# Splitting the one-hot construction of the gates stage between DVE, ScalarE and GpSimd, with the iota row held in PSUM and the first two expert gathers issued in that stage

A Trainium2 kernel in raw Bass, reviewed for correctness before it was run.

## The reference

~~~python
import math
import jax, jax.numpy as jnp
from jax import lax
import numpy as np
D_MODEL = 1024
BATCH = 1
SEQ = 256
DEPTH = 2
CTX_LEN = 256
GRID_W = 64
EPS = 1e-6
SSM_WIDTH = 512
SSM_GROUP = 16
SSM_GROUPS = SSM_WIDTH // SSM_GROUP
SSM_STATE = 64
DT_MIN = 0.001
DT_MAX = 0.1
RET_WIDTH = 512
RET_HEADS = 4
RET_HEAD_DIM = RET_WIDTH // RET_HEADS
RET_CHUNK = 128
ROPE_BASE = 10000.0
PEER_HEADS = 8
PEER_NKEYS = 128
PEER_EXPERTS = PEER_NKEYS * PEER_NKEYS
PEER_DKEY = 128
PEER_TOPK = 16
PEER_BLOCK = 128
IN_COLS = SSM_WIDTH + 4 * RET_WIDTH + 2 * D_MODEL
IN_SPLITS = (SSM_WIDTH, SSM_WIDTH + RET_WIDTH, SSM_WIDTH + 2 * RET_WIDTH,
             SSM_WIDTH + 3 * RET_WIDTH, SSM_WIDTH + 4 * RET_WIDTH,
             SSM_WIDTH + 4 * RET_WIDTH + D_MODEL)
kernel_name = "hybrid_s5_retention_peer_diffusion_trunk"
def _rmsnorm(x, g):
    xf = x.astype(jnp.float32)
    y = xf * lax.rsqrt(jnp.mean(xf * xf, axis=-1, keepdims=True) + EPS)
    return (y * g.astype(jnp.float32)).astype(x.dtype)
def _modulate(h, shift, scale):
    return h * (1.0 + scale) + shift
def _s5_discretise(lam_re, lam_im, log_dt):
    lam = lax.complex(lam_re.astype(jnp.float32), lam_im.astype(jnp.float32))
    dt = jnp.exp(log_dt.astype(jnp.float32))[:, None]
    lam_bar = jnp.exp(lam * dt)
    b_fac = (lam_bar - 1.0) / lam
    return lam_bar, b_fac
def _ssm_combine(e1, e2):
    a1, b1 = e1
    a2, b2 = e2
    return a1 * a2, a2 * b1 + b2
def _s5_scan(bu, lam_bar, b_fac, h0):
    b = bu * b_fac
    if h0 is not None:
        b = b.at[:, 0].add(lam_bar * h0)
    a = jnp.broadcast_to(lam_bar, b.shape)
    _, h = lax.associative_scan(_ssm_combine, (a, b), axis=1)
    return h
def _s5(u, uc, B_re, B_im, C_re, C_im, d_skip, lam_re_f, lam_im_f, log_dt_f,
        lam_re_b, lam_im_b, log_dt_b, with_ctx_out):
    f32 = jnp.float32
    b_in = lax.complex(B_re.astype(f32), B_im.astype(f32))
    c_out = lax.complex(C_re.astype(f32), C_im.astype(f32))
    d = d_skip.astype(f32).reshape(SSM_GROUPS, SSM_GROUP)
    def grouped(t):
        return t.astype(f32).reshape(t.shape[0], t.shape[1], SSM_GROUPS, SSM_GROUP)
    def drive(tg):
        return jnp.einsum('blgi,gpi->blgp', tg.astype(jnp.complex64), b_in)
    def readout(h, tg):
        y = jnp.einsum('blgp,gip->blgi', h, c_out).real + d * tg
        return y.reshape(y.shape[0], y.shape[1], SSM_WIDTH)
    fwd = _s5_discretise(lam_re_f, lam_im_f, log_dt_f)
    bwd = _s5_discretise(lam_re_b, lam_im_b, log_dt_b)
    flip = lambda t: jnp.flip(t, axis=1)
    ug, ucg = grouped(u), grouped(uc)
    bu, bu_c = drive(ug), drive(ucg)
    hc_f = _s5_scan(bu_c, *fwd, None)
    hc_b = flip(_s5_scan(flip(bu_c), *bwd, None))
    h_f = _s5_scan(bu, *fwd, hc_f[:, -1])
    h_b = flip(_s5_scan(flip(bu), *bwd, hc_b[:, 0]))
    y = readout(h_f + h_b, ug)
    yc = readout(hc_f + hc_b, ucg) if with_ctx_out else None
    return y, yc
def _rotate(t, cos, sin):
    t1, t2 = jnp.split(t, 2, axis=-1)
    return jnp.concatenate([t1 * cos - t2 * sin, t1 * sin + t2 * cos], axis=-1)
def _rope2d(t, cos_r, sin_r, cos_c, sin_c):
    tf = t.astype(jnp.float32)
    tr, tc = jnp.split(tf, 2, axis=-1)
    out = jnp.concatenate([_rotate(tr, cos_r, sin_r), _rotate(tc, cos_c, sin_c)], axis=-1)
    return out.astype(t.dtype)
def _heads(t):
    nb, l, _ = t.shape
    return t.reshape(nb, l, RET_HEADS, RET_HEAD_DIM).transpose(0, 2, 1, 3)
def _retention_dir(q, k, v, log_gamma, state0, strict, with_out):
    f32 = jnp.float32
    nb, nh, l, dh = q.shape
    nc = l // RET_CHUNK
    blk = lambda t: t.astype(f32).reshape(nb, nh, nc, RET_CHUNK, dh)
    qb, kb, vb = blk(q), blk(k), blk(v)
    pos = jnp.arange(RET_CHUNK, dtype=f32)
    lg = log_gamma[:, None]
    k_decay = jnp.exp((RET_CHUNK - 1.0 - pos)[None] * lg)
    kv = jnp.einsum('bhncd,bhnce,hc->bhnde', kb, vb, k_decay)
    chunk_decay = jnp.exp(RET_CHUNK * log_gamma)[None, :, None, None]
    def step(s, kv_n):
        return chunk_decay * s + kv_n, s
    final, s_before = lax.scan(step, state0, jnp.moveaxis(kv, 2, 0))
    if not with_out:
        return None, final
    s_before = jnp.moveaxis(s_before, 0, 2)
    diff = pos[:, None] - pos[None, :]
    mask = diff > 0 if strict else diff >= 0
    dmat = jnp.where(mask[None], jnp.exp(jnp.where(mask, diff, 0.0)[None] * log_gamma[:, None, None]), 0.0)
    scores = jnp.einsum('bhncd,bhnmd->bhncm', qb, kb) * dmat[None, :, None]
    inner = jnp.einsum('bhncm,bhnme->bhnce', scores, vb)
    q_decay = jnp.exp((pos + 1.0)[None] * lg)
    cross = jnp.einsum('bhncd,bhnde,hc->bhnce', qb, s_before, q_decay)
    return (inner + cross).reshape(nb, nh, l, dh), final
def _retention(q, k, v, qc, kc, vc, lg_f, lg_b, with_ctx_out):
    nb, nh, _, dh = q.shape
    zero = jnp.zeros((nb, nh, dh, dh), jnp.float32)
    flip = lambda t: jnp.flip(t, axis=2)
    oc_f, sc_f = _retention_dir(qc, kc, vc, lg_f, zero, False, with_ctx_out)
    oc_b, sc_b = _retention_dir(flip(qc), flip(kc), flip(vc), lg_b, zero, True, with_ctx_out)
    o_f, _ = _retention_dir(q, k, v, lg_f, sc_f, False, True)
    o_b, _ = _retention_dir(flip(q), flip(k), flip(v), lg_b, sc_b, True, True)
    o = o_f + flip(o_b)
    oc = oc_f + flip(oc_b) if with_ctx_out else None
    return o, oc
def _ret_out(o, g):
    nb, nh, l, dh = o.shape
    of = o.transpose(0, 2, 1, 3)
    of = of * lax.rsqrt(jnp.mean(of * of, axis=-1, keepdims=True) + EPS)
    return of.reshape(nb, l, nh * dh).astype(g.dtype) * jax.nn.silu(g)
def _merge(y_s, y_r, gate_s, gate_r, w_ssm_glu, w_ret_up, w_out):
    a, b = jnp.split(jax.nn.gelu(y_s) @ w_ssm_glu, 2, axis=-1)
    ys = a * jax.nn.sigmoid(b)
    yr = y_r @ w_ret_up
    m = jax.nn.sigmoid(gate_s) * ys + jax.nn.sigmoid(gate_r) * yr
    return m @ w_out
def _mixer(h, hc, rope, w_in, B_re, B_im, C_re, C_im, d_skip, lam_re_f, lam_im_f, log_dt_f,
           lam_re_b, lam_im_b, log_dt_b, w_ssm_glu, ret_decay_f, ret_decay_b, w_ret_up, w_out,
           with_ctx_out):
    u, q, k, v, g, gs, gr = jnp.split(h @ w_in, IN_SPLITS, axis=-1)
    uc, qc, kc, vc, gc, gsc, grc = jnp.split(hc @ w_in, IN_SPLITS, axis=-1)
    ys, ysc = _s5(u, uc, B_re, B_im, C_re, C_im, d_skip, lam_re_f, lam_im_f, log_dt_f,
                  lam_re_b, lam_im_b, log_dt_b, with_ctx_out)
    k_scale = RET_HEAD_DIM ** -0.5
    q_h = _rope2d(_heads(q), *rope)
    k_h = _rope2d(_heads(k), *rope) * k_scale
    qc_h, kc_h = _heads(qc), _heads(kc) * k_scale
    lg_f = -jnp.exp(ret_decay_f.astype(jnp.float32))
    lg_b = -jnp.exp(ret_decay_b.astype(jnp.float32))
    o, oc = _retention(q_h, k_h, _heads(v), qc_h, kc_h, _heads(vc), lg_f, lg_b, with_ctx_out)
    y = _merge(ys.astype(h.dtype), _ret_out(o, g), gs, gr, w_ssm_glu, w_ret_up, w_out)
    if not with_ctx_out:
        return y, None
    yc = _merge(ysc.astype(hc.dtype), _ret_out(oc, gc), gsc, grc, w_ssm_glu, w_ret_up, w_out)
    return y, yc
def _peer(h, w_q, sub_keys, expert_u, expert_v):
    shape = h.shape
    tokens = h.reshape(-1, D_MODEL)
    n_blocks = tokens.shape[0] // PEER_BLOCK
    half = PEER_DKEY // 2
    def block(tb):
        t = tb.shape[0]
        qr = (tb @ w_q).reshape(t, PEER_HEADS, 2, half)
        s = jnp.einsum('thsk,hsnk->thsn', qr, sub_keys).astype(jnp.float32)
        top_s, top_i = lax.top_k(s, PEER_TOPK)
        cand_s = top_s[:, :, 0, :, None] + top_s[:, :, 1, None, :]
        cand_i = top_i[:, :, 0, :, None] * PEER_NKEYS + top_i[:, :, 1, None, :]
        best_s, best_j = lax.top_k(cand_s.reshape(t, PEER_HEADS, PEER_TOPK * PEER_TOPK), PEER_TOPK)
        idx = jnp.take_along_axis(cand_i.reshape(t, PEER_HEADS, PEER_TOPK * PEER_TOPK), best_j, axis=-1)
        gate = jax.nn.softmax(best_s, axis=-1)
        act = jax.nn.gelu(jnp.einsum('td,thkd->thk', tb, expert_u[idx]).astype(jnp.float32),
                          approximate=False)
        w = (gate * act).astype(tb.dtype)
        return jnp.einsum('thk,thkd->td', w, expert_v[idx])
    out = lax.map(block, tokens.reshape(n_blocks, PEER_BLOCK, D_MODEL))
    return out.reshape(shape)
def setup_inputs(seed: int = 0) -> dict:
    key = jax.random.key(seed)
    ks = iter(jax.random.split(key, 40))
    nrm = lambda shape, s: jax.random.normal(next(ks), shape, jnp.float32) * s
    G, P, I, H = SSM_GROUPS, SSM_STATE, SSM_GROUP, RET_HEADS
    lam_im0 = math.pi * jnp.arange(P, dtype=jnp.float32)
    ret0 = jnp.log(-jnp.log(1.0 - 2.0 ** (-5.0 - jnp.arange(H, dtype=jnp.float32))))
    log_dt = lambda: jax.random.uniform(next(ks), (DEPTH, G), jnp.float32,
                                        math.log(DT_MIN), math.log(DT_MAX))
    return {
        "x": nrm((BATCH, SEQ, D_MODEL), 1.0),
        "c": nrm((BATCH, D_MODEL), 1.0),
        "ctx": nrm((BATCH, CTX_LEN, D_MODEL), 1.0),
        "c_ctx": nrm((D_MODEL,), 1.0),
        "w_mod": nrm((DEPTH, D_MODEL, 6 * D_MODEL), 0.5 * D_MODEL ** -0.5),
        "b_mod": nrm((DEPTH, 6 * D_MODEL), 0.02),
        "norm1_g": 1.0 + nrm((DEPTH, D_MODEL), 0.02),
        "norm2_g": 1.0 + nrm((DEPTH, D_MODEL), 0.02),
        "w_in": nrm((DEPTH, D_MODEL, IN_COLS), D_MODEL ** -0.5),
        "ssm_B_re": nrm((DEPTH, G, P, I), (2.0 * I) ** -0.5),
        "ssm_B_im": nrm((DEPTH, G, P, I), (2.0 * I) ** -0.5),
        "ssm_C_re": nrm((DEPTH, G, I, P), 0.5),
        "ssm_C_im": nrm((DEPTH, G, I, P), 0.5),
        "ssm_D": nrm((DEPTH, SSM_WIDTH), 1.0),
        "ssm_lam_re_f": -0.5 + nrm((DEPTH, G, P), 0.01),
        "ssm_lam_im_f": lam_im0 + nrm((DEPTH, G, P), 0.01),
        "ssm_log_dt_f": log_dt(),
        "ssm_lam_re_b": -0.5 + nrm((DEPTH, G, P), 0.01),
        "ssm_lam_im_b": lam_im0 + nrm((DEPTH, G, P), 0.01),
        "ssm_log_dt_b": log_dt(),
        "w_ssm_glu": nrm((DEPTH, SSM_WIDTH, 2 * D_MODEL), SSM_WIDTH ** -0.5),
        "ret_decay_f": ret0 + nrm((DEPTH, H), 0.05),
        "ret_decay_b": ret0 + nrm((DEPTH, H), 0.05),
        "w_ret_up": nrm((DEPTH, RET_WIDTH, D_MODEL), RET_WIDTH ** -0.5),
        "w_out": nrm((DEPTH, D_MODEL, D_MODEL), D_MODEL ** -0.5),
        "peer_w_q": nrm((DEPTH, D_MODEL, PEER_HEADS * PEER_DKEY), D_MODEL ** -0.5),
        "peer_sub_keys": nrm((DEPTH, PEER_HEADS, 2, PEER_NKEYS, PEER_DKEY // 2), (PEER_DKEY // 2) ** -0.5),
        "peer_u": nrm((DEPTH, PEER_EXPERTS, D_MODEL), D_MODEL ** -0.5),
        "peer_v": nrm((DEPTH, PEER_EXPERTS, D_MODEL), 0.5),
        "final_norm_g": 1.0 + nrm((D_MODEL,), 0.02),
    }
def reference(x, c, ctx, c_ctx, w_mod, b_mod, norm1_g, norm2_g, w_in, ssm_B_re, ssm_B_im,
              ssm_C_re, ssm_C_im, ssm_D, ssm_lam_re_f, ssm_lam_im_f, ssm_log_dt_f,
              ssm_lam_re_b, ssm_lam_im_b, ssm_log_dt_b, w_ssm_glu, ret_decay_f, ret_decay_b,
              w_ret_up, w_out, peer_w_q, peer_sub_keys, peer_u, peer_v, final_norm_g):
    seq = x.shape[1]
    rows = seq // GRID_W
    row_ids = jnp.repeat(jnp.arange(rows, dtype=jnp.float32), GRID_W)
    col_ids = jnp.tile(jnp.arange(GRID_W, dtype=jnp.float32), rows)
    n_freq = RET_HEAD_DIM // 4
    freqs = ROPE_BASE ** (-jnp.arange(n_freq, dtype=jnp.float32) / n_freq)
    ang_r = row_ids[:, None] * freqs[None]
    ang_c = col_ids[:, None] * freqs[None]
    rope = (jnp.cos(ang_r), jnp.sin(ang_r), jnp.cos(ang_c), jnp.sin(ang_c))
    xc = ctx
    for i in range(DEPTH):
        last = i == DEPTH - 1
        mod = jax.nn.silu(c) @ w_mod[i] + b_mod[i]
        mod_c = jax.nn.silu(c_ctx) @ w_mod[i] + b_mod[i]
        sh1, sc1, g1, sh2, sc2, g2 = jnp.split(mod[:, None, :], 6, axis=-1)
        sh1c, sc1c, g1c, sh2c, sc2c, g2c = jnp.split(mod_c, 6, axis=-1)
        h = _modulate(_rmsnorm(x, norm1_g[i]), sh1, sc1)
        hc = _modulate(_rmsnorm(xc, norm1_g[i]), sh1c, sc1c)
        y, yc = _mixer(h, hc, rope, w_in[i], ssm_B_re[i], ssm_B_im[i], ssm_C_re[i], ssm_C_im[i],
                       ssm_D[i], ssm_lam_re_f[i], ssm_lam_im_f[i], ssm_log_dt_f[i],
                       ssm_lam_re_b[i], ssm_lam_im_b[i], ssm_log_dt_b[i], w_ssm_glu[i],
                       ret_decay_f[i], ret_decay_b[i], w_ret_up[i], w_out[i], not last)
        x = x + g1 * y
        h2 = _modulate(_rmsnorm(x, norm2_g[i]), sh2, sc2)
        x = x + g2 * _peer(h2, peer_w_q[i], peer_sub_keys[i], peer_u[i], peer_v[i])
        if not last:
            xc = xc + g1c * yc
            hc2 = _modulate(_rmsnorm(xc, norm2_g[i]), sh2c, sc2c)
            xc = xc + g2c * _peer(hc2, peer_w_q[i], peer_sub_keys[i], peer_u[i], peer_v[i])
    return _rmsnorm(x, final_norm_g)
_drawn_inputs = setup_inputs
def setup_inputs(seed=0):
    import zlib
    import numpy as np
    out = dict(_drawn_inputs(seed))
    spreads = {}
    factors = {'norm1_g': 4.664,
     'norm2_g': 3.085,
     'ssm_lam_re_f': 8.0,
     'ssm_lam_re_b': 8.0,
     'final_norm_g': 2.933}
    for name, (base, spread) in spreads.items():
        noise = np.random.default_rng([zlib.crc32(name.encode()), seed]).standard_normal(out[name].shape)
        drawn = base * np.exp(spread * noise) if base else spread * noise
        out[name] = __import__('jax').numpy.asarray(drawn.astype(out[name].dtype))
    for name, factor in factors.items():
        out[name] = (out[name] * factor).astype(out[name].dtype)
    return out
~~~

## The kernel before

This version passed the check below.

Parts that the change does not touch are left out, as marked.

~~~python
import math
from contextlib import ExitStack
import concourse.bass as bass
import numpy as np
from concourse import mybir
P = 128
DM = 1024
KD = DM // P
CTX, SEQ = 256, 256
TL = CTX + SEQ
DEPTH = 2
SSM = 512
NT = 16
CT = SSM // P
RH = 4
GRID_W = 64
EPS = 1e-6
NH, NK, TOPK = 8, 128, 16
CANDS = TOPK + (TOPK - 1) * TOPK // 2
HALF = 64
RING = 4
SLOT = 2048
MOD_UNITS = 24
FRONT_UNITS = 6
DIST_UNIT = 1
S5_ITER = 4
MERGE_UNITS, OUT_UNITS, WQ_UNITS = 8, 4, 4
# ... lines 28 to 31 left out
ALU = mybir.AluOpType
ACT = mybir.ActivationFunctionType
AX_X = mybir.AxisListType.X
C_ID, C_ONES_D, C_ONES_H, C_IOTA, C_PERM, C_I16, C_EPS, C_HPI = 0, 128, 256, 384, 512, 640, 656, 657
C_SEL = 658
C_POW, C_DIAG = 660, 677
C_N = 693
NG, T8 = 32, 8
NC = TL // T8
M_T, M_COS, M_SIN, M_N = 0, NC, NC + SEQ, NC + 2 * SEQ
N_BMOD, N_G, N_FG, N_LAM, N_DEC, N_D, N_C = 0, 96, 128, 136, 328, 344, 360
N_N = 376
# ... lines 44 to 47 left out
TWO_PI_IN = 6.283185
S_LR, S_RHO, S_RHI, S_RLO, S_BR, S_BI = range(6)
S_DT, S_TH, S_T0, S_T1, S_T2, S_COS, S_SIN, S_K, S_R = range(6, 15)
LANES = DEPTH * NG
B_FRE, B_FIM, B_BRE, B_BIM, B_RE, B_IM, B_CRE, B_CIM = range(8)
STAGES = [("mod", 0, 0)]
# ... lines 54 to 59 left out
def next_mod(stage):
    return {("route", 0, 1): 0, ("route", 0, 0): 1}.get(stage)
def dense_tokens(l):
    return 384 if l < DEPTH - 1 else 256
def units_of(stage):
# ... lines 65 to 72 left out
BASE = first_units()
# ... lines 74 to 81 left out
def units_before(st):
    return NK * passes_done(st)
def groups_before(st):
    return sum(dense_tokens(s[1]) // 4 for s in STAGES[:STAGES.index(st)] if s[0] == "gates")
NEAR, BACK = NK // 2, 16
def spills_before(st):
    return sum(dense_tokens(s[1]) // 8 for s in STAGES[:STAGES.index(st)] if s[0] == "gates" and s[1] < DEPTH - 1)
def routes_by(l):
    return 2 if l < DEPTH - 1 else 3
def norms_before(st):
# ... lines 92 to 108 left out
def build_program(nc, a, until=None):
    stages = STAGES if until is None else STAGES[:until]
    ctx = ExitStack()
    with ctx:
        def sb(name, shape, dt=F32, on=ctx):
            return on.enter_context(nc.sbuf_tensor(name, shape, dt))
        def sem(name):
            return ctx.enter_context(nc.semaphore(name))
# ... lines 117 to 248 left out
        ps = ctx.enter_context(nc.psum_tensor("ps", [P, 8, 512], F32))
# ... lines 250 to 252 left out
        mcst_in = sem("mcst_in")
        x_held = sem("x_held")
        x_low_back, x_half_back, x_back = sem("x_low_back"), sem("x_half_back"), sem("x_back")
        stored = sem("stored")
# ... lines 257 to 263 left out
            sem("k_ps"), sem("k_copied"), sem("kbar_ready"), sem("k_out"), sem("m_in"))
        u2_ps, u2_copied, s_ps, s_taken, hx_ready = (
            sem("u2_ps"), sem("u2_copied"), sem("s_ps"), sem("s_taken"), sem("hx_ready"))
        yn_ps, yn_ready, yt_ps = sem("yn_ps"), sem("yn_ready"), sem("yt_ps")
        sq_ready, mean_ready, std_ready, h_ready = sem("sq_ready"), sem("mean_ready"), sem("std_ready"), sem("h_ready")
        h_scaled = sem("h_scaled")
        proj_out = sem("proj_out")
        phase_ready, table_ready = sem("phase_ready"), sem("table_ready")
        eq_ready, eq_times = sem("eq_ready"), sem("eq_times")
        rope_ps, roped = sem("rope_ps"), sem("roped")
        decay_arg, decay_ready = sem("decay_arg"), sem("decay_ready")
        score_ps, sd_ready, o_ps, o_copied = sem("score_ps"), sem("sd_ready"), sem("o_ps"), sem("o_copied")
        osq_ready, omean_ready, ostd_ready, yr_ready, ys_ready = (
            sem("osq_ready"), sem("omean_ready"), sem("ostd_ready"), sem("yr_ready"), sem("ys_ready"))
        gates_on, sg_ready, m_ready, x_ready = sem("gates_on"), sem("sg_ready"), sem("m_ready"), sem("x_ready")
        qr_ready, score_out, score_ready = sem("qr_ready"), sem("score_out"), sem("score_ready")
        exp_in, exp_out, pick_ready, pick_ps, pick_col = (
            sem("exp_in"), sem("exp_out"), sem("pick_ready"), sem("pick_ps"), sem("pick_col"))
        hot_eq, hot_times = sem("hot_eq"), sem("hot_times")
        hot_ready, gate_ps, gate_ready = sem("hot_ready"), sem("gate_ps"), sem("gate_ready")
        uhi_ready, ulo_ready, vhi_ready, vlo_ready = sem("uhi_ready"), sem("ulo_ready"), sem("vhi_ready"), sem("vlo_ready")
        a_ready, act_ready, w_ready, y_ready, y_col = (
            sem("a_ready"), sem("act_ready"), sem("w_ready"), sem("y_ready"), sem("y_col"))
        gidx_ready, dot_ready, gw_ready, acc_done = sem("gidx_ready"), sem("dot_ready"), sem("gw_ready"), sem("acc_done")
        acc_zero = sem("acc_zero")
        gate_back = sem("gate_back")
        spill_out = [sem(f"spill_out{b}") for b in range(2)]
        gather_in = [sem(f"gather_in{b}") for b in range(2)]
        y_copied, a_copied, sum_ready = sem("y_copied"), sem("a_copied"), sem("sum_ready")
        fin_ready = sem("fin_ready")
        ident = cst[:, C_ID:C_ID + P]
        iota = cst[:, C_IOTA:C_IOTA + P]
        eps = cst[:, C_EPS:C_EPS + 1]
        def sp_(k):
            return s5p[:, k, :] if k < 6 else s5w[:, k - 6, :]
        def bc_part(u, n, w=1):
            return ring[:, u % RING, n * P:(n + w) * P]
# ... lines 301 to 308 left out
        CREDIT = {s.name: n for s, n in ((mod_row, 4), (gate_ready, 4), (gate_ps, 4), (w_ready, 2))}
        def count(eng, s, n):
            eng.wait_ge(s, n + CREDIT[s.name])
        def layer_width(l):
            return (0, TL) if l < DEPTH - 1 else (CTX, TL)
        def peer_tiles(l):
            if l < DEPTH - 1:
                return h2a, idxA, gateA, actA, whA, wlA
            return h2b, idxB, gateB, actB, whB, wlB
        def gather_arrived(eng, slot, i):
            eng.wait_ge(gather_in[slot % 2], i * 32 + 16 * (slot // 2 + 1))
        block = ctx.enter_context(nc.Block())
        @block.sync
        def _(sp):
# ... lines 323 to 325 left out
            def load(u, src, i=None, per=0):
# ... lines 327 to 333 left out
                sp.dma_start(ring[:, u % RING, 0:w], src).then_inc(unit_in[u % RING], 16)
            def stream(u, src, count):
                head = RING if u < RING else 0
                for k in range(head):
                    load(u + k, src[k])
                turns_ = (count - head) // RING
                with sp.Fori(0, turns_) as i:
                    for k in range(RING):
                        load(u + head + k, src[bass.ds(i * RING + (head + k), 1)].rearrange("o p n -> (o p) n"), i, RING)
            for st in stages:
# ... lines 344 to 380 left out
                elif kind == "route":
# ... lines 382 to 386 left out
                    if half is not None:
                        stream(u + WQ_UNITS, a["w_mod"][l + 1, MOD_UNITS // 2 * half:MOD_UNITS // 2 * (half + 1)], MOD_UNITS // 2)
                elif kind == "gates" and l < DEPTH - 1:
                    gb, e = groups_before(st), BASE[("experts", l, 0)]
                    for k in range(RING):
                        load(e + k, a["experts"][l, k])
                    with sp.Fori(0, dense_tokens(l) // 16) as i:
                        for b in range(2):
                            count(sp, gate_ready, i * 4 + (gb + 2 * b + 2))
                            sp.dma_start(a["gate_scratch"][bass.ds(i * 2 + b, 1)].rearrange("o p n t -> (o p) n t"),
                                         spill[:, b, :, :]).then_inc(spill_out[b], 16)
                elif kind == "experts" and l < DEPTH - 1:
                    back = a["gate_scratch"].rearrange("m p n t -> p m n t")
                    def turns(first, n):
                        with sp.Fori(0, n) as i:
                            for k in range(RING):
                                load(u + first + k, a["experts"][l, bass.ds(i * RING + (first + k), 1)].rearrange(
                                    "o p n -> (o p) n"), i, RING)
                    for b in range(NEAR // BACK):
                        turns(RING + BACK * b, BACK // RING)
                        s_ = slice(BACK * b, BACK * (b + 1))
                        for parity in range(2):
                            sp.wait_ge(spill_out[parity], 8 * spills_before(st))
                        count(sp, w_ready, units_before(st) + BACK * (b + 1))
                        sp.dma_start(gateA[:, :, s_, :], back[:, :, s_, :]).then_inc(gate_back, 16)
                    turns(RING + NEAR, (NK - NEAR) // RING - 1)
                elif kind == "experts":
                    stream(u, a["experts"][l], NK)
                elif kind == "final":
                    sp.wait_ge(fin_ready, KD)
                    sp.dma_start(a["out"], fout[:, :, :]).then_inc(stored, 16)
                    sp.wait_ge(stored, 16)
        @block.gpsimd
        def _(pool):
            for st in stages:
                kind, l, h = st
                if kind == "route":
                    p = passes_before(st)
                    if p + 1 == routes_by(l):
                        pool.wait_ge(h_ready, KD * (norms_before(("norm2", l, h)) + 1))
                        pool.dma_start(a["x_scratch"], xT[:, :, :]).then_inc(x_held, 16)
                    for tb in range(2):
                        pool.wait_ge(eq_ready, 2 * p + tb + 1)
                        e4 = eq[:, tb, 0, :, :].rearrange("p (h k) a -> p h k a", h=NH)
                        t4 = topf[:, tb, 0::2, :].unsqueeze(2).to_broadcast([P, NH, TOPK, TOPK])
                        pool.tensor_tensor(e4, e4, t4, ALU.mult).then_inc(eq_times, 1)
                elif kind == "experts":
                    if l < DEPTH - 1:
                        pool.wait_ge(gidx_ready, 1)
                        pool.wait_ge(pick_col, 2)
                        for k in range(NK):
                            if k >= 2:
                                pool.wait_ge(acc_done, k - 1)
                            pool.indirect_dma_start(gbuf[:, k % 2, :], None, a["expert_rows"],
                                                    bass.IndirectOffsetOnAxis(gidx[:, k:k + 1], 0)
                                                    ).then_inc(gather_in[k % 2], 16)
                    lo_, up_ = slice(0, KD // 2), slice(KD // 2, KD)
                    mine, other = slice(CTX, TL), slice(0, CTX)
                    pool.wait_ge(a_ready, units_before(st) + NK)
                    pool.dma_start(xT[:, lo_, :], a["x_scratch"][:, lo_, :]).then_inc(x_low_back, 16)
                    pool.wait_ge(y_ready, l + 1)
                    pool.dma_start(xT[:, up_, mine], a["x_scratch"][:, up_, mine]).then_inc(x_half_back, 16)
                    pool.dma_start(xT[:, up_, other], a["x_scratch"][:, up_, other]).then_inc(x_back, 16)
        @block.tensor
        def _(pe):
            pe.wait_ge(const_in, 48)
            def mm(out, w, x, start, stop, **k):
                return pe.matmul(out, w, x, start=start, stop=stop, **k)
            def norm_mean(st, sqb, w):
                n = norms_before(st)
                for k in range(KD):
                    pe.wait_ge(sq_ready, KD * n + k + 1)
                    last = mm(ps[:, 7, 0:w], cst[:, C_ONES_D:C_ONES_D + P], sqb[:, k, :], k == 0, k == KD - 1)
                last.then_inc(mean_ready, 1)
            def mod_rows(u, l, first, n, bank, cond):
                with pe.Fori(0, n // RING) as i:
                    for k in range(RING):
                        v = u + k
                        arrived(pe, v, i, RING)
                        count(pe, mod_row, i * RING + (l * MOD_UNITS + first + k - 3))
                        w = slot(v, KD, 256)
                        for half in range(2):
# ... lines 469 to 472 left out
                        last.then_inc(used[v % RING], 1)
            def mod_columns(l, s0, s1, row, bank):
                count(pe, mod_row, l * MOD_UNITS + MOD_UNITS // 6 * s1)
                for c in range(s0 * KD, s1 * KD):
                    last = mm(ps[:, bank, 2 * c:2 * c + 2], row[:, c * P:(c + 1) * P], cst[:, C_SEL:C_SEL + 2], True, True)
                last.then_inc(mod_col, 1)
            for st in stages:
# ... lines 480 to 719 left out
                        pe.wait_ge(cond_ready, 2 + half)
                        mod_rows(u + WQ_UNITS, l + 1, MOD_UNITS // 2 * half, MOD_UNITS // 2, 4, cond1)
                        mod_columns(l + 1, 3 * half, 3 * half + 3, mrow1, 2)
                    pe.wait_ge(pick_ready, p + 1)
                    for tb in range(2 if h else 1):
                        for k in range(3):
                            last = pe.transpose(ps[:, tb, k * P:(k + 1) * P], pick[:, tb, k, :], ident)
                    if not h:
                        for c in range(KD):
                            last = pe.transpose(ps[:, 4 + c // 4, (c % 4) * P:(c % 4) * P + P], h2T[:, c, P:2 * P], ident)
                    last.then_inc(pick_ps, 1)
                elif kind == "gates":
                    gb = groups_before(st)
                    with pe.Fori(0, dense_tokens(l) // 16) as i:
                        for g in range(4):
                            count(pe, gate_ready, i * 4 + (gb + g - 3))
                            pe.wait_ge(hot_ready, i * 4 + (gb + g + 1))
                            pe.wait_ge(hot_times, i * 4 + (gb + g + 1))
                            for t in range(4):
                                last = mm(ps[:, 4 + g, t * P:(t + 1) * P], hot[:, g, 0, t, :], hot[:, g, 1, t, :], True, True)
                            last.then_inc(gate_ps, 1)
                elif kind == "experts":
                    ub, tiles = units_before(st), dense_tokens(l) // P
                    h2, _, _, _, wh, wl = peer_tiles(l)
                    count(pe, gate_ready, groups_before(st))
                    pe.wait_ge(pick_col, routes_by(l))
                    for b in range(2 * tiles):
                        mm(ps[:, b, :], zeros[:, :], cst[:, 0:512], True, False)
                    def up(k, i):
                        v = u + k
                        pe.wait_ge(ulo_ready, i * RING + (ub + k + 1))
                        hi, lo_ = ehi[:, k % 2, :], elo[:, v % RING, 0:DM]
                        for c in range(KD):
                            s_ = slice(c * P, (c + 1) * P)
                            if l:
                                mm(ps[:, 4 + k % 4, :], hi[:, s_], h2[:, c, :, :].rearrange("p s t -> p (s t)"), c == 0, False)
                                last = mm(ps[:, 4 + k % 4, 0:256], lo_[:, s_], h2[:, c, 0, :], False, c == KD - 1)
# ... lines 757 to 762 left out
                    def down(k, i):
                        v = u + k
                        pe.wait_ge(vlo_ready, i * RING + (ub + k + 1))
                        count(pe, w_ready, i * RING + (ub + k + 1))
                        hi, lo_ = ehi[:, 2 + k % 2, :], elo[:, v % RING, DM:2 * DM]
                        for tb in range(tiles):
# ... lines 769 to 792 left out
                    else:
                        pe.wait_ge(y_copied, 3)
                        pe.wait_ge(acc_done, NK)
                        for d in range(KD):
                            s_ = slice(d * P, (d + 1) * P)
# ... lines 798 to 801 left out
        def _(act):
# ... lines 803 to 807 left out
            def stddev(st, rs, w):
                n = norms_before(st)
                act.wait_ge(mean_ready, n + 1)
                act.activation(rs[:, 0:w], ps[:, 7, 0:w], ACT.Sqrt, bias=eps).then_inc(std_ready, 1)
            def shifted(st, dst, w, lo, row):
                n = norms_before(st)
                for k in range(KD):
# ... lines 815 to 820 left out
            def filled(cond, n):
                act.wait_ge(cond_zero, n)
                act.activation(cond[:, :, 0:2], par[:, N_C:N_C + 16].rearrange("p (k b) -> p k b", b=2), ACT.Copy
                               ).then_inc(cond_ready, 1)
            def mod_rows(u, row, first, n, bank):
                with act.Fori(0, n // RING) as i:
                    for k in range(RING):
                        unit_used(act, u + k, i, RING)
                        act.activation(row[:, bass.ds(i * (256 * RING) + 256 * (first + k), 256)],
                                       ps[:, bank + k, 0:256], ACT.Copy).then_inc(mod_row, 1)
            for st in stages:
                kind, l, h = st
# ... lines 833 to 862 left out
                elif kind == "front":
# ... lines 864 to 869 left out
                    for k in range(FRONT_UNITS):
# ... lines 871 to 879 left out
                        else:
                            dst, src = kT[:, 2 * k - 8:2 * k - 6, :], ps[:, b:b + 2, :]
                        act.activation(dst, src, ACT.Copy).then_inc(proj_out, 1)
                elif kind == "s5":
                    lo, hi = layer_width(l)
# ... lines 885 to 895 left out
                    def weights_out(i, c):
                        n = 4 * l + i
                        act.wait_ge(w_ps, 2 * n + c + 1)
                        act.activation(wk[:, c, :, :].rearrange("p g x -> p (g x)"),
                                       ps[:, 4:6, :].rearrange("p b x -> p (b x)"), ACT.Copy).then_inc(w_copied, 1)
                    def taps_out(i):
                        n = 4 * l + i
                        act.wait_ge(k_ps, n + 1)
                        act.wait_ge(k_out, 16 * n)
                        src = ps[:, 6, :].rearrange("p (g x) -> p g x", g=2)[:, :, 0:240]
                        act.activation(kbar[:, :, :], src, ACT.Copy).then_inc(k_copied, 1)
                    def chunks_out(i):
                        n = 4 * l + i
# ... lines 909 to 919 left out
                    def columns_out(i):
                        n = 4 * l + i
                        act.wait_ge(yt_ps, n + 1)
                        act.activation(uT[:, i, :].rearrange("p (c t) -> p c t", t=T8),
                                       ps[:, 7, :].rearrange("p (t c) -> p c t", t=T8), ACT.Copy).then_inc(ys_ready, 1)
                    def side_out(k, i):
                        unit_used(act, u + 4 * i + 1 + k)
                        b = 2 * (k % 2)
                        act.activation(pj[:, 6 * i + 2 * k:6 * i + 2 * k + 2, lo:hi], ps[:, b:b + 2, 0:w_],
                                       ACT.Copy).then_inc(proj_out, 1)
                    chunks_out(0)
                    weights_out(0, 0)
# ... lines 932 to 951 left out
                elif kind == "ret":
# ... lines 953 to 961 left out
                    for hd in range(RH):
                        act.wait_ge(o_ps, l * RH + hd + 1)
                        act.activation(oT[:, hd, lo:hi], ps[:, 6 + hd % 2, lo:hi], ACT.Copy).then_inc(o_copied, 1)
                    act.wait_ge(o_copied, RH * (l + 1))
                    act.activation(osq[:, :, lo:hi], oT[:, :, lo:hi], ACT.Square).then_inc(osq_ready, 1)
# ... lines 967 to 979 left out
                elif kind == "route":
                    p = passes_before(st)
                    def scores_out(k):
                        act.wait_ge(score_out, WQ_UNITS * p + k + 1)
                        b = 2 + 2 * (k % 2)
                        act.activation(sc[:, :, 4 * k:4 * k + 4, :].rearrange("p t a n -> p t (a n)"), ps[:, b:b + 2, :],
                                       ACT.Copy).then_inc(score_ready, 1)
                    for k in range(WQ_UNITS):
                        unit_used(act, u + k)
                        act.activation(qrT[:, 2 * k:2 * k + 2, :],
                                       ps[:, k % 2, :].rearrange("p (a b) -> p a b", a=2), ACT.Copy).then_inc(qr_ready, 1)
                        if k:
                            scores_out(k - 1)
# ... lines 993 to 999 left out
                    act.wait_ge(pick_ps, p + 1)
                    idxT = peer_tiles(l)[1]
                    if h:
                        act.activation(idxT[:, :, 0:256].rearrange("p k (b t) -> p b k t", b=2),
                                       ps[:, 0:2, 0:3 * P].rearrange("p b (k t) -> p b k t", k=3), ACT.Copy
                                       ).then_inc(pick_col, 1)
                    else:
                        act.activation(h2n[:, :], ps[:, 4:6, :].rearrange("p b d -> p (b d)"), ACT.Copy)
                        act.activation(idxT[:, :, 256:384], ps[:, 0, 0:3 * P].rearrange("p (k t) -> p k t", k=3), ACT.Copy
                                       ).then_inc(pick_col, 1)
                elif kind == "gates":
                    gb, ng = groups_before(st), dense_tokens(l) // 4
                    _, idxT, gate, _, _, _ = peer_tiles(l)
                    def columns(n):
                        count(act, gate_ps, gb + n + 2)
                        b, m = 4 + n % 4, n // 2
                        src = ps[:, b:b + 2, :].rearrange("p b (t n) -> p n b t", n=NK)
                        if l:
                            dst = gate[:, :, 4 * n:4 * n + 8].rearrange("p n (b t) -> p n b t", b=2)
                            act.activation(dst, src, ACT.Copy).then_inc(gate_ready, 2)
                        else:
                            near, far = gate[:, m, :, :], spill[:, m % 2, :, :]
                            act.activation(near.rearrange("p n (b t) -> p n b t", b=2), src[:, 0:NEAR, :, :], ACT.Copy)
                            if m >= 2:
                                act.wait_ge(spill_out[m % 2], 16 * (m // 2))
                            act.activation(far.rearrange("p n (b t) -> p n b t", b=2), src[:, NEAR:NK, :, :], ACT.Copy
                                           ).then_inc(gate_ready, 2)
                    for n in range(ng):
                        act.wait_ge(hot_eq, gb + n + 1)
                        for t in range(3):
                            k = 4 * n + t
                            o = hot[:, n % 4, 1, t, :]
                            last = act.activation(o, o, ACT.Copy, scale=idxT[:, 2, k:k + 1])
                        last.then_inc(hot_times, 1)
                        if n % 2 and n > 2:
                            columns(n - 3)
                    columns(ng - 2)
                elif kind == "experts":
                    ub = units_before(st)
                    actT = peer_tiles(l)[3]
                    def u_high(k, i):
                        arrived(act, u + k, i, RING)
                        if k >= 2 or not isinstance(i, int):
                            act.wait_ge(a_ready, i * RING + (ub + k - 1))
                        act.activation(ehi[:, k % 2, :], ring[:, (u + k) % RING, 0:DM], ACT.Copy).then_inc(uhi_ready, 1)
                    act.wait_ge(x_held, 16 * (l + 1))
                    u_high(0, 0)
                    u_high(1, 0)
# ... lines 1048 to 1050 left out
                    def gathered(k, i):
                        act.wait_ge(dot_ready, i * RING + (k + 1))
                        at = bass.ds(i * RING + k, 1)
                        own.link(act.activation(ga[:, at], ga[:, at], ACT.Gelu))
                        act.activation(gw[:, at], ga[:, at], ACT.Copy, scale=gval[:, at]).then_inc(gw_ready, 1)
                    def step(k, i, ahead):
                        unit_used(act, u + k - 2, i, RING)
                        act.activation(ehi[:, 2 + k % 2, :], ring[:, (u + k) % RING, DM:2 * DM], ACT.Copy
                                       ).then_inc(vhi_ready, 1)
                        if not l:
                            gathered(k, i)
                        act.wait_ge(a_ready, i * RING + (ub + k + 1))
                        count(act, w_ready, i * RING + (ub + k - 1))
                        if l:
                            act.activation(actT[:, k % 2, :], ps[:, 4 + k % 4, 0:256], ACT.Copy).then_inc(a_copied, 1)
                            act.wait_ge(sum_ready, i * RING + (k + 1))
                            act.activation(actT[:, k % 2, :], actT[:, k % 2, :], ACT.Gelu).then_inc(act_ready, 1)
# ... lines 1068 to 1078 left out
                    act.wait_ge(y_ready, l + 1)
                    for tb in range(dense_tokens(l) // P):
                        act.activation(yout[:, tb, :], ps[:, 2 * tb:2 * tb + 2, :], ACT.Copy).then_inc(y_copied, 1)
        @block.vector
        def _(dve):
# ... lines 1084 to 1086 left out
            dve.wait_ge(const_in, 48)
            for s_ in (mod_row, gate_ready, gate_ps, w_ready):
                dve.sem_inc(s_, CREDIT[s_.name])
            def inverted(st, rs, w):
# ... lines 1091 to 1116 left out
            for st in stages:
# ... lines 1118 to 1370 left out
                elif kind == "route":
# ... lines 1372 to 1375 left out
                    for hd in range(NH + 1):
# ... lines 1377 to 1379 left out
                        K = [(sc[:, tb, 2 * hd + s_, :], top[:, tb, 2 * hd + s_, :], topi[:, tb, 2 * hd + s_, :],
                              sc2[:, 2 * tb + s_, :]) for tb, s_ in streams if key]
                        S = [(cand[:, tb, :], best[:, tb, hd - 1, :], besti[:, tb, hd - 1, :], cand2[:, tb, :])
# ... lines 1383 to 1396 left out
                        if key:
                            for tb in range(2):
                                one, two = top[:, tb, 2 * hd, :], top[:, tb, 2 * hd + 1, :]
                                v.tensor_scalar(cand[:, tb, 0:TOPK], two, one[:, 0:1], None, ALU.add)
                                last = v.tensor_tensor(
                                    cand[:, tb, TOPK:CANDS].rearrange("p (a b) -> p a b", b=8),
                                    one[:, 1:TOPK].unsqueeze(2).to_broadcast([P, TOPK - 1, 8]),
                                    two[:, 0:8].unsqueeze(1).to_broadcast([P, TOPK - 1, 8]), ALU.add)
                        link(last)
                    b3 = best[:, :, :, :].rearrange("p t h k -> p (t h) k")
                    g3 = place[:, :].rearrange("p (t k) -> p t k", k=TOPK)
                    link(v.tensor_copy(g3, b3[:, :, 0:1].to_broadcast([P, 2 * NH, TOPK])))
                    v.tensor_tensor(b3, b3, g3, ALU.subtract).then_inc(exp_in, 1)
                    v.tensor_copy(topf[:, :, :, :], topi[:, :, :, :])
# ... lines 1411 to 1418 left out
                    link(v.tensor_tensor(rb, rb, place[:, :], ALU.add))
                    i16 = cst[:, C_I16:C_I16 + TOPK].unsqueeze(1).to_broadcast([P, NH * TOPK, TOPK])
                    for tb in range(2):
                        for s_ in range(2):
                            last = v.tensor_tensor(eq[:, tb, s_, :, :],
                                                   rank[:, s_, tb, :].unsqueeze(2).to_broadcast([P, NH * TOPK, TOPK]),
                                                   i16, ALU.is_equal)
                            if s_ == 0:
                                last.then_inc(eq_ready, 1)
                    link(last)
                    for tb in range(2):
                        e4 = eq[:, tb, 1, :, :].rearrange("p (h k) a -> p h k a", h=NH)
                        t4 = topf[:, tb, 1::2, :].unsqueeze(2).to_broadcast([P, NH, TOPK, TOPK])
                        last = v.tensor_tensor(e4, e4, t4, ALU.mult)
                    link(last)
# ... lines 1434 to 1438 left out
                    for tb in range(2):
                        v.tensor_tensor(pick[:, tb, 2, :].rearrange("p (h k) -> p h k", h=NH), best[:, tb, :, :],
                                        ssum[:, NH * tb:NH * tb + NH].unsqueeze(2).to_broadcast([P, NH, TOPK]), ALU.mult)
                    for tb in range(2):
                        dve.wait_ge(eq_times, 2 * p + tb + 1)
                        last = v.tensor_reduce(pick[:, tb, 0, :], eq[:, tb, 0, :, :], AX_X, ALU.add)
                    last.then_inc(pick_ready, 1)
                    if not h:
                        dve.wait_ge(pick_ready, p + 1)
                        v.tensor_copy(gval[:, :], pick[:, 1, 2, :])
                        link(v.scalar_tensor_tensor(place[:, 0:P], pick[:, 1, 0, :], float(NK), pick[:, 1, 1, :],
                                                    ALU.mult, ALU.add))
                        v.tensor_copy(gidx[:, :], place[:, 0:P]).then_inc(gidx_ready, 1)
                    half = next_mod(st)
                    if half is not None:
                        mod_tables(l + 1, 3 * half, 3 * half + 3, 2)
                elif kind == "gates":
                    gb = groups_before(st)
                    idxT = peer_tiles(l)[1]
                    dve.wait_ge(pick_col, routes_by(l))
                    dve.wait_ge(x_held, 16 * (l + 1))
                    for n in range(dense_tokens(l) // 4):
                        g, k = n % 4, 4 * n + 3
                        count(dve, gate_ps, gb + n - 3)
                        v.tensor_tensor(hot[:, g, 1, 0:3, :], iota.unsqueeze(1).to_broadcast([P, 3, P]),
                                        idxT[:, 1, 4 * n:4 * n + 3].unsqueeze(2).to_broadcast([P, 3, P]), ALU.is_equal
                                        ).then_inc(hot_eq, 1)
                        v.tensor_scalar(hot[:, g, 1, 3, :], iota, idxT[:, 1, k:k + 1], idxT[:, 2, k:k + 1],
                                        ALU.is_equal, ALU.mult)
                        v.tensor_tensor(hot[:, g, 0, :, :], iota.unsqueeze(1).to_broadcast([P, 4, P]),
                                        idxT[:, 0, 4 * n:4 * n + 4].unsqueeze(2).to_broadcast([P, 4, P]), ALU.is_equal
                                        ).then_inc(hot_ready, 1)
                elif kind == "experts":
                    ub = units_before(st)
                    _, _, gate, actT, wh, wl = peer_tiles(l)
                    def u_low(k, i):
                        dve.wait_ge(uhi_ready, i * RING + (ub + k + 1))
                        r = (u + k) % RING
                        v.tensor_tensor(elo[:, r, 0:DM], ring[:, r, 0:DM], ehi[:, k % 2, :].bitcast(F32), ALU.subtract
                                        ).then_inc(ulo_ready, 1)
                    if not l:
                        v.memset(yg[:, :], 0.0).then_inc(acc_zero, 1)
                    u_low(0, 0)
                    u_low(1, 0)
                    def dot(k, i):
                        gather_arrived(dve, k, i)
                        at = bass.ds(i * RING + k, 1)
                        rows = gbuf[:, k % 2, 0:DM]
                        v.scalar_tensor_tensor(rows, rows, 1.0, h2n[:, :], ALU.mult, ALU.mult, accum_out=ga[:, at]
                                               ).then_inc(dot_ready, 1)
                    def add_row(k, i):
                        dve.wait_ge(gw_ready, i * RING + (k + 1))
                        dve.wait_ge(acc_zero, 1)
                        dve.wait_ge(acc_done, i * RING + k)
                        at = bass.ds(i * RING + k, 1)
                        v.scalar_tensor_tensor(yg[:, :], gbuf[:, k % 2, DM:2 * DM], gw[:, at], yg[:, :], ALU.mult, ALU.add
                                               ).then_inc(acc_done, 1)
                    def step(k, i, ahead, first=0):
                        b, k = k % 2, first + k
# ... lines 1498 to 1512 left out
                        if l:
                            g = gate[:, bass.ds(i * RING + k, 1), :].rearrange("p o t -> p (o t)")
                        else:
                            g = gate[:, :, bass.ds(i * RING + k % NEAR, 1), :].rearrange("p m o t -> p m (o t)")
                            w_ = w_.rearrange("p (m t) -> p m t", t=8)
                        link(v.tensor_tensor(w_, w_, g, ALU.mult))
# ... lines 1519 to 1586 left out
def layouts(i):
    f = lambda k: np.asarray(i[k])
    L = DEPTH
# ... lines 1590 to 1606 left out
    for c, (B, C) in enumerate((("ssm_B_re", "ssm_C_re"), ("ssm_B_im", "ssm_C_im"))):
        B, C = f(B).reshape(L, 4, 8, 64, 16).transpose(0, 1, 3, 2, 4), f(C).reshape(L, 4, 8, 16, 64).transpose(0, 1, 4, 2, 3)
# ... lines 1609 to 1641 left out
def kernel(**inputs):
# ... lines 1643 to 1646 left out
    aps = {k: nc.dram_tensor(f"in_{k}", a.shape, F32, kind="ExternalInput").ap() for k, a in arrays.items()}
    aps["out"] = nc.dram_tensor("out_t", (P, KD, SEQ), F32, kind="ExternalOutput").ap()
    aps["x_scratch"] = nc.dram_tensor("x_scratch", (P, KD, TL), F32, kind="Internal").ap()
    aps["gate_scratch"] = nc.dram_tensor("gate_scratch", (384 // 8, P, NK - NEAR, 8), F32, kind="Internal").ap()
    aps["k_scratch"] = nc.dram_tensor("k_scratch", (4 * DEPTH, P, 2, 240), F32, kind="Internal").ap()
# ... lines 1652 to 1656 left out
~~~

## The change

The change takes load off DVE and ScalarE in the gates stage by letting GpSimd build the scaled one-hot rows of tokens 2 and 3 of every group of four, signalled on `hot_pool`. DVE keeps the unscaled rows of tokens 0 and 1 and all the first-key rows, and ScalarE scales only tokens 0 and 1. ScalarE copies the iota row once per layer into PSUM bank 0, so that each DVE compare has one SBUF input and stays off the read port it shares with GpSimd. The first two row gathers move into GpSimd's gates branch so that they still start as soon as the indices exist.

~~~diff
--- before.py
+++ after.py
@@ -278,9 +278,9 @@
         gates_on, sg_ready, m_ready, x_ready = sem("gates_on"), sem("sg_ready"), sem("m_ready"), sem("x_ready")
         qr_ready, score_out, score_ready = sem("qr_ready"), sem("score_out"), sem("score_ready")
         exp_in, exp_out, pick_ready, pick_ps, pick_col = (
             sem("exp_in"), sem("exp_out"), sem("pick_ready"), sem("pick_ps"), sem("pick_col"))
-        hot_eq, hot_times = sem("hot_eq"), sem("hot_times")
+        hot_eq, hot_times, hot_pool, iota_ready = sem("hot_eq"), sem("hot_times"), sem("hot_pool"), sem("iota_ready")
         hot_ready, gate_ps, gate_ready = sem("hot_ready"), sem("gate_ps"), sem("gate_ready")
         uhi_ready, ulo_ready, vhi_ready, vlo_ready = sem("uhi_ready"), sem("ulo_ready"), sem("vhi_ready"), sem("vlo_ready")
         a_ready, act_ready, w_ready, y_ready, y_col = (
             sem("a_ready"), sem("act_ready"), sem("w_ready"), sem("y_ready"), sem("y_col"))
@@ -417,8 +417,11 @@
                     sp.dma_start(a["out"], fout[:, :, :]).then_inc(stored, 16)
                     sp.wait_ge(stored, 16)
         @block.gpsimd
         def _(pool):
+            def gather(k):
+                pool.indirect_dma_start(gbuf[:, k % 2, :], None, a["expert_rows"],
+                                        bass.IndirectOffsetOnAxis(gidx[:, k:k + 1], 0)).then_inc(gather_in[k % 2], 16)
             for st in stages:
                 kind, l, h = st
                 if kind == "route":
                     p = passes_before(st)
@@ -429,18 +432,29 @@
                         pool.wait_ge(eq_ready, 2 * p + tb + 1)
                         e4 = eq[:, tb, 0, :, :].rearrange("p (h k) a -> p h k a", h=NH)
                         t4 = topf[:, tb, 0::2, :].unsqueeze(2).to_broadcast([P, NH, TOPK, TOPK])
                         pool.tensor_tensor(e4, e4, t4, ALU.mult).then_inc(eq_times, 1)
+                elif kind == "gates":
+                    gb = groups_before(st)
+                    idxT = peer_tiles(l)[1]
+                    pool.wait_ge(pick_col, routes_by(l))
+                    if l < DEPTH - 1:
+                        pool.wait_ge(gidx_ready, 1)
+                        for k in range(2):
+                            gather(k)
+                    pool.wait_ge(x_held, 16 * (l + 1))
+                    for n in range(dense_tokens(l) // 4):
+                        count(pool, gate_ps, gb + n - 3)
+                        for t in (2, 3):
+                            k = 4 * n + t
+                            last = pool.tensor_scalar(hot[:, n % 4, 1, t, :], iota, idxT[:, 1, k:k + 1], idxT[:, 2, k:k + 1],
+                                                      ALU.is_equal, ALU.mult)
+                        last.then_inc(hot_pool, 1)
                 elif kind == "experts":
                     if l < DEPTH - 1:
-                        pool.wait_ge(gidx_ready, 1)
-                        pool.wait_ge(pick_col, 2)
-                        for k in range(NK):
-                            if k >= 2:
-                                pool.wait_ge(acc_done, k - 1)
-                            pool.indirect_dma_start(gbuf[:, k % 2, :], None, a["expert_rows"],
-                                                    bass.IndirectOffsetOnAxis(gidx[:, k:k + 1], 0)
-                                                    ).then_inc(gather_in[k % 2], 16)
+                        for k in range(2, NK):
+                            pool.wait_ge(acc_done, k - 1)
+                            gather(k)
                     lo_, up_ = slice(0, KD // 2), slice(KD // 2, KD)
                     mine, other = slice(CTX, TL), slice(0, CTX)
                     pool.wait_ge(a_ready, units_before(st) + NK)
                     pool.dma_start(xT[:, lo_, :], a["x_scratch"][:, lo_, :]).then_inc(x_low_back, 16)
@@ -734,8 +748,9 @@
                         for g in range(4):
                             count(pe, gate_ready, i * 4 + (gb + g - 3))
                             pe.wait_ge(hot_ready, i * 4 + (gb + g + 1))
                             pe.wait_ge(hot_times, i * 4 + (gb + g + 1))
+                            pe.wait_ge(hot_pool, i * 4 + (gb + g + 1))
                             for t in range(4):
                                 last = mm(ps[:, 4 + g, t * P:(t + 1) * P], hot[:, g, 0, t, :], hot[:, g, 1, t, :], True, True)
                             last.then_inc(gate_ps, 1)
                 elif kind == "experts":
@@ -1023,11 +1038,13 @@
                             if m >= 2:
                                 act.wait_ge(spill_out[m % 2], 16 * (m // 2))
                             act.activation(far.rearrange("p n (b t) -> p n b t", b=2), src[:, NEAR:NK, :, :], ACT.Copy
                                            ).then_inc(gate_ready, 2)
+                    act.wait_ge(pick_col, routes_by(l))
+                    act.activation(ps[:, 0, 0:P], iota, ACT.Copy).then_inc(iota_ready, 1)
                     for n in range(ng):
                         act.wait_ge(hot_eq, gb + n + 1)
-                        for t in range(3):
+                        for t in range(2):
                             k = 4 * n + t
                             o = hot[:, n % 4, 1, t, :]
                             last = act.activation(o, o, ACT.Copy, scale=idxT[:, 2, k:k + 1])
                         last.then_inc(hot_times, 1)
@@ -1456,17 +1473,17 @@
                     gb = groups_before(st)
                     idxT = peer_tiles(l)[1]
                     dve.wait_ge(pick_col, routes_by(l))
                     dve.wait_ge(x_held, 16 * (l + 1))
+                    dve.wait_ge(iota_ready, l + 1)
+                    row = ps[:, 0, 0:P].unsqueeze(1)
                     for n in range(dense_tokens(l) // 4):
-                        g, k = n % 4, 4 * n + 3
+                        g = n % 4
                         count(dve, gate_ps, gb + n - 3)
-                        v.tensor_tensor(hot[:, g, 1, 0:3, :], iota.unsqueeze(1).to_broadcast([P, 3, P]),
-                                        idxT[:, 1, 4 * n:4 * n + 3].unsqueeze(2).to_broadcast([P, 3, P]), ALU.is_equal
+                        v.tensor_tensor(hot[:, g, 1, 0:2, :], row.to_broadcast([P, 2, P]),
+                                        idxT[:, 1, 4 * n:4 * n + 2].unsqueeze(2).to_broadcast([P, 2, P]), ALU.is_equal
                                         ).then_inc(hot_eq, 1)
-                        v.tensor_scalar(hot[:, g, 1, 3, :], iota, idxT[:, 1, k:k + 1], idxT[:, 2, k:k + 1],
-                                        ALU.is_equal, ALU.mult)
-                        v.tensor_tensor(hot[:, g, 0, :, :], iota.unsqueeze(1).to_broadcast([P, 4, P]),
+                        v.tensor_tensor(hot[:, g, 0, :, :], row.to_broadcast([P, 4, P]),
                                         idxT[:, 0, 4 * n:4 * n + 4].unsqueeze(2).to_broadcast([P, 4, P]), ALU.is_equal
                                         ).then_inc(hot_ready, 1)
                 elif kind == "experts":
                     ub = units_before(st)
~~~

## The check

The check is the build for the chip, then a run in the instruction-level simulator with its race detector on. The run must end, and the outputs must be finite and agree with the reference within bounds. The ways it can end:

A. it passes
B. a data race: two accesses to the same memory (SBUF, PSUM or DRAM) that nothing orders, a PSUM bank conflict among them
C. a semaphore race: a wait that different increments can meet, or an increment or clear that is not ordered with a wait and can change what the wait sees
D. deadlock or hang: instructions wait on each other for ever, whether the build finds the cycle, the simulator stops, or the run times out
E. NaN or inf turns up in an output or on the way
F. wrong values: finite, but they differ from the reference by more than the check allows
G. a read of memory that was never written or still holds another tile's data, or an access out of bounds
H. the build refuses the kernel: no space, an operand or instruction that the hardware rules do not allow, or a check of the builder such as low-precision accumulation
I. the chip stops the program with an error

## The review, before the run

**PSUM bank 0 (new use).**
- Before: the last writers are the PE transposes of `pick`. ScalarE reads them after `pick_ps`, and then waits on `pick_col` itself before `act.activation(ps[:, 0, 0:P], iota, ACT.Copy)`. This closes both the write after PE and ScalarE's own write after read.
- During: DVE waits `iota_ready, l + 1`. ScalarE increments it once per gates stage, so the values are 1 and 2. The gates matmuls write banks 4 to 7 and `columns` reads the same four. The layer-1 modulation work in route uses bank 4 upwards and bank 2. Nothing else visible touches bank 0.
- After: the experts' zeroing matmul overwrites bank 0. PE has by then waited for the last `hot_ready`, which sits on the last DVE read of `row`. The `hot_eq` reads come earlier in DVE order. The matmul uses `start=True`, so the ScalarE write leaves no accumulation hazard.

**`hot` slots.**
- DVE writes `1, 0:2`, ScalarE scales tokens 0 and 1 after `hot_eq`, and Pool writes tokens 2 and 3. DVE writes all of `0`. All eight rows are covered and the slices are disjoint.
- PE waits on `hot_ready`, `hot_times` and `hot_pool` at `i * 4 + (gb + g + 1)`. Pool increments once per group: 96 in layer 0, then 64 from `gb` = 96. The counts agree.
- Only token 3 carries the increment. Each Pool core takes its instructions in order, so completion of token 3 on all cores covers token 2.
- Reuse: `count(pool, gate_ps, gb + n - 3)` is a wait for `gb + n + 1`. With the credit of 4, group `n - 4` brings the semaphore to exactly that value, so PE has finished with the slot.

**First trips and the credit.** Pool waits for 1 to 4 at n = 0 to 3, which only DVE's `sem_inc` of 4 can meet. PE's first increment follows `hot_ready` from DVE, so the increments are totally ordered. PE already waits on `gate_ready` in the same way.

**Memory under `hot`.** DVE's existing `x_held` wait suggests that `hot` lies over `xT`. Pool repeats that wait, and also waits on `pick_col`, which follows DVE's `pick_ready`. DVE work after `pick_ready` in the last layer-0 route is the `gidx` block, covered by Pool's `gidx_ready` wait, and `mod_tables`. The latter would matter only if it touched memory under `hot`. Layer 1 has no such work.

**Pool's reads.** Pool never waits on `const_in`, yet it reads `iota`. PE waits for 48, then `pick_ps` and `pick_col` carry that order to Pool. `idxT` is complete at `pick_col` 2 in layer 0 and 3 in layer 1.

**Gathers.** Pool formerly had no gates branch, so gathers 0 and 1 were already issued directly after route under the same two waits. Their overlap with gates is therefore not new. Gathers 2 to 127 keep `acc_done, k - 1`, and the increments of `gather_in` are unchanged.

**Deadlock.** Pool group n needs only PE group n - 4. ScalarE's `columns(n - 3)` needs groups n - 3 and n - 2, whose Pool rows do not depend on ScalarE's later work. DVE's `iota_ready` needs only `pick_col`. No cycle appears.

**Operands and numerics.** Pool's operands are in SBUF. DVE takes one PSUM and one SBUF input, within the limit that the Trainium skill's PSUM page gives. The PSUM write goes to the F32 tensor `ps`. Integers 0 to 127 survive the copy, and compare followed by multiply is the operation DVE used before.

**Least trust.** The call `pool.tensor_scalar(... ALU.is_equal, ALU.mult)` deserves it. It has two pointer scalars, the dtype of `hot` is not visible, and the builder must accept this form on GpSimd. Next is hidden aliasing under `hot`, then the two extra semaphores against the limit.

A 86%, B 5%, C 1%, D 1%, E 0.5%, F 1%, G 0.5%, H 4.5%, I 0.5%

Forecast: A

## The result

The version passed the check. It also gave the right result on a Trainium2 chip.

## An earlier try

An earlier version of this change failed with a data race:

~~~text
RaceCondition: Single-core race (core 0)
WRITE(ps) without proper synchronization with prior op READ(ps) which is Activation instruction #226, but this WRITE is only synchronized with Activation instructions through #224.
Prior Instruction I-6527 : ACT Activation out=[dt.float32@idxA_set+256:[[1152, 128], [384, 3], [1, 128]]] in=[dt.float32@ps_set:[[4096, 128], [1, 384]], 0, 1, 0] func=ActivationFunctionType.Copy  update:S[pick_col]++1
Current Instruction I-6528 : ACT Activation out=[dt.float32@ps_set:[[4096, 128], [1, 128]]] in=[dt.float32@cst_set+384:[[693, 128], [1, 128]], 0, 1, 0] func=ActivationFunctionType.Copy  update:S[iota_ready]++1
~~~

From that version to this one:

~~~diff
--- before.py
+++ after.py
@@ -1033,18 +1033,19 @@
                             dst = gate[:, :, 4 * n:4 * n + 8].rearrange("p n (b t) -> p n b t", b=2)
                             act.activation(dst, src, ACT.Copy).then_inc(gate_ready, 2)
                         else:
                             near, far = gate[:, m, :, :], spill[:, m % 2, :, :]
                             act.activation(near.rearrange("p n (b t) -> p n b t", b=2), src[:, 0:NEAR, :, :], ACT.Copy)
                             if m >= 2:
                                 act.wait_ge(spill_out[m % 2], 16 * (m // 2))
                             act.activation(far.rearrange("p n (b t) -> p n b t", b=2), src[:, NEAR:NK, :, :], ACT.Copy
                                            ).then_inc(gate_ready, 2)
+                    act.wait_ge(pick_col, routes_by(l))
                     act.activation(ps[:, 0, 0:P], iota, ACT.Copy).then_inc(iota_ready, 1)
                     for n in range(ng):
                         act.wait_ge(hot_eq, gb + n + 1)
                         for t in range(2):
                             k = 4 * n + t
                             o = hot[:, n % 4, 1, t, :]
                             last = act.activation(o, o, ACT.Copy, scale=idxT[:, 2, k:k + 1])
                         last.then_inc(hot_times, 1)
                         if n % 2 and n > 2:
~~~

## Which parts matter

Each of these was run through the same check:

- the change without its part at lines 433 to 442 (from `elif kind == "experts":`) of the kernel before: deadlocked ("DeadlockException: Deadlock detected! / simulate(): machine quiescent with 45 timeline(s) still parked — deadlock: /   core 0 I-11083: parked on SemWait { wait: SyncWait { sync_type: semaphore, id: 186, ant_name: Some("gate_ready"), wait_mode: sem_ge_reg, wait_value: None, wait_reg: Some("SP_tmp_401") }, receive_overhead_ns: 0 }")

## Why

**Bank 0 hand-over on ScalarE.** The earlier try decides this place. It had the same `act.activation(ps[:, 0, 0:P], iota, ACT.Copy).then_inc(iota_ready, 1)` but no wait in front of it. The detector named the pair: the write to `ps` against the prior ScalarE read #226 that fills `idxA` and increments `pick_col`, with the write synchronised only through #224.

Both instructions sit on one engine, and program order was not accepted as an order between them. Waits on `pick_col` in the DVE and Pool branches order those engines, not this write. The added `act.wait_ge(pick_col, routes_by(l))` is met only when the read has completed. The count is 2 in layer 0 and 3 in layer 1, which includes the last route. A count of 1 in layer 0 would already be met by the first route and would leave the same read open (not run).

**Bank 0 afterwards.** DVE waits `iota_ready, l + 1`, and ScalarE increments once per gates stage. During the stage PE writes banks `4 + g`, and `columns` reads banks 4 to 7. Before PE zeroes bank 0 in the experts stage it has waited for the last `hot_ready`, which covers the second DVE compare of the last group. It has also waited for `hot_times`, which ScalarE gives only after `hot_eq` and so covers the first compare. The copy is made again in layer 1 because the layer-0 experts overwrote the bank. Waiting for 1 there would let DVE read before the new copy (not run).

**`hot_pool`.** Pool increments once per group, 384/4 = 96 times in layer 0 and 256/4 = 64 times in layer 1. PE waits for `i * 4 + (gb + g + 1)`, which ends at 160.

The run without the Pool hunk shows that these increments carry the stage. With the gates branch gone nothing increments `hot_pool`, so PE's first wait, for 1, never ends. That wait stands ahead of PE's `last.then_inc(gate_ps, 1)`, so `gate_ps` stays at its credit of 4. `columns(0)` on ScalarE waits for 6, ahead of its `gate_ready` increment, so `gate_ready` also stays at 4. SP's first `gate_ready` wait in the gates stage needs 0 + 2 + 4 = 6. The message shows SP parked on `gate_ready`; the rest of the chain is read from the code.

**Slot reuse in `hot`.** `count(pool, gate_ps, gb + n - 3)` waits for `gb + n + 1`. With the credit of 4, that value is reached when PE has finished group n - 4, the last user of slot `n % 4`. A count one lower would let Pool write while PE may still be reading (not run). DVE and ScalarE hold tokens 0 and 1 of `hot[:, g, 1]` and Pool holds 2 and 3, so Pool's writes are disjoint from theirs.

**Gathers.** Gathers 0 and 1 keep the waits they had, `gidx_ready` and `pick_col`. Before the change Pool had no gates branch, so they were already issued straight after the route stage. Gathers 2 to 127 keep `acc_done, k - 1`.

**Numerics.** The copied values are the integers 0 to 127 in an F32 bank. Pool's pair `ALU.is_equal, ALU.mult` is the one DVE used before for token 3.

**Not settled.** No run removed the `iota_ready` wait, and Pool's `x_held` and `gate_ps` waits went only together with its whole gates branch, so the need of each rests on reading. That `hot` shares bytes with `xT` is inferred from the `x_held` waits alone. Nothing above shows whether the change saves time.

## On a chip

This version was also run on a Trainium2 chip and gave the right result, so correctness is shown there for that run. What stays open is the speed: the Trainium skill's SBUF page says that a DVE instruction with two SBUF inputs contends with a GpSimd instruction that reads SBUF, and no timing above shows what moving iota to PSUM gains.

## The review in hindsight

The forecast was right. The step that decided it was the first one: the review noted that ScalarE reads the `pick` transposes in bank 0 and then "waits on `pick_col` itself" before writing the iota row, and that this closes "ScalarE's own write after read". The earlier try failed at exactly that pair when the line was absent, so the review looked for an order in the right place and did not accept program order on one engine as enough there.

The run in which the Pool hunk was removed and the machine stopped agrees with the review's reading that PE's waits need Pool's `hot_pool` increments. It does not test the counts, 96 and 64, which rest on the code and on the run that ended.

One argument has a second ground in the code. For the zeroing of bank 0 it rested the `hot_eq` reads on "earlier in DVE order". The explicit chain is `hot_eq` to ScalarE's `hot_times` to PE's wait. The place it trusted least, the operand form of Pool's `tensor_scalar`, gave no trouble in the build or on the chip.

## What to carry to other kernels

When a change gives a PSUM bank or buffer a new use, find its last reader, even on the engine that will now write it, and look for a semaphore wait between the two; the race detector refused a ScalarE write behind a ScalarE read that had only program order. A wait by other engines on the same semaphore does not by itself order this engine's write. When work moves to another engine, count the new semaphore's increments against the consumer's waits over all layers, because a missing producer can stop the stages downstream and the parked wait that is reported may be several engines away.
